# A change to a kernel

A Trainium2 kernel in raw Bass. Each change is traced through the code before it is run; then its result is given, and at the end why.

## The inputs

From the reference program:

~~~python
D_MODEL = 2048
BATCH = 1
SEQ = 512
DEPTH = 1
DEC_BATCH = 8
DEC_SEQ = 8
PAST_LEN = 2048
PAGE_SIZE = 128
HEAD_DIM_A = 64
N_HEADS_A = D_MODEL // 128
N_KV_A = N_HEADS_A // 4
GROUP_A = N_HEADS_A // N_KV_A
WINDOW = 128
ATTN_BLOCK = 128
N_HEADS_R = 8
DK_R = D_MODEL // (4 * N_HEADS_R)
DV_R = 2 * DK_R
RET_CHUNK = 128
PEER_HEADS = 8
N_KEYS = 128
N_EXPERTS = N_KEYS * N_KEYS
PEER_TOPK = 16
D_KEY = 256
D_KEY_HALF = D_KEY // 2
PEER_BLOCK = 128
PLE_DIM = 256
ROPE_THETA = 10000.0
EPS = 1e-6
NEG_INF = -1e30
IN_SIZES = (N_HEADS_A * HEAD_DIM_A, N_KV_A * HEAD_DIM_A, N_KV_A * HEAD_DIM_A,
            N_HEADS_R * DK_R, N_HEADS_R * DK_R, N_HEADS_R * DV_R, N_HEADS_R * DV_R,
            D_MODEL, D_MODEL)
IN_COLS = sum(IN_SIZES)
kernel_name = "hybrid_swa_retention_peer_step"
_drawn_inputs = setup_inputs
def setup_inputs(seed: int = 0) -> dict:
    key = jax.random.key(seed)
    ks = jax.random.split(key, 24)
    f = jnp.float32
    nrm = lambda k, shape, s=1.0: jax.random.normal(k, shape, f) * s
    gain = lambda k, shape: 1.0 + 0.02 * jax.random.normal(k, shape, f)
    return {
        "x_prompt": nrm(ks[0], (BATCH, SEQ, D_MODEL)),
        "x_sample": nrm(ks[1], (DEC_BATCH, DEC_SEQ, D_MODEL)),
        "cache_k_win": nrm(ks[2], (DEPTH, DEC_BATCH, WINDOW, N_KV_A, HEAD_DIM_A)),
        "cache_v_win": nrm(ks[3], (DEPTH, DEC_BATCH, WINDOW, N_KV_A, HEAD_DIM_A)),
        "state_ret": nrm(ks[4], (DEPTH, DEC_BATCH, N_HEADS_R, DK_R, DV_R)),
        "p_prompt": nrm(ks[5], (DEPTH, BATCH, SEQ, PLE_DIM)),
        "p_sample": nrm(ks[6], (DEPTH, DEC_BATCH, DEC_SEQ, PLE_DIM)),
        "ln1": gain(ks[7], (DEPTH, D_MODEL)),
        "w_in": nrm(ks[8], (DEPTH, D_MODEL, IN_COLS), D_MODEL ** -0.5),
        "attn_sinks": nrm(ks[9], (DEPTH, N_HEADS_A), 0.5),
        "ln_ret": gain(ks[10], (DEPTH, N_HEADS_R * DV_R)),
        "w_branch_attn": nrm(ks[11], (DEPTH, N_HEADS_A * HEAD_DIM_A, D_MODEL), (N_HEADS_A * HEAD_DIM_A) ** -0.5),
        "w_branch_ret": nrm(ks[12], (DEPTH, N_HEADS_R * DV_R, D_MODEL), (N_HEADS_R * DV_R) ** -0.5),
        "w_out": nrm(ks[13], (DEPTH, D_MODEL, D_MODEL), D_MODEL ** -0.5),
        "ln2": gain(ks[14], (DEPTH, D_MODEL)),
        "w_peer_query": nrm(ks[15], (DEPTH, D_MODEL, PEER_HEADS * D_KEY), D_MODEL ** -0.5),
        "peer_sub_keys": nrm(ks[16], (DEPTH, 2, N_KEYS, D_KEY_HALF), D_KEY_HALF ** -0.5),
        "peer_u": nrm(ks[17], (DEPTH, N_EXPERTS, D_MODEL), D_MODEL ** -0.5),
        "peer_v": nrm(ks[18], (DEPTH, N_EXPERTS, D_MODEL), PEER_HEADS ** -0.5),
        "ln_ple": gain(ks[19], (DEPTH, D_MODEL)),
        "w_ple_gate": nrm(ks[20], (DEPTH, D_MODEL, D_MODEL), D_MODEL ** -0.5),
        "w_ple_proj": nrm(ks[21], (DEPTH, PLE_DIM, D_MODEL), PLE_DIM ** -0.5),
        "ln_final": gain(ks[22], (D_MODEL,)),
    }
def setup_inputs(seed=0):
    import zlib
    import numpy as np
    out = dict(_drawn_inputs(seed))
    spreads = {}
    factors = {'attn_sinks': 31.979, 'ln_ret': 11.412, 'ln_ple': 200.0, 'ln_final': 22.543, 'ln2': 9.599}
    for name, (base, spread) in spreads.items():
        noise = np.random.default_rng([zlib.crc32(name.encode()), seed]).standard_normal(out[name].shape)
        drawn = base * np.exp(spread * noise) if base else spread * noise
        out[name] = __import__('jax').numpy.asarray(drawn.astype(out[name].dtype))
    for name, factor in factors.items():
        out[name] = (out[name] * factor).astype(out[name].dtype)
    return out
~~~

## The kernel

This version passes the check below. Parts that the changes do not touch are left out, as marked.

~~~python
from contextlib import ExitStack, contextmanager
import numpy as np
import concourse.bass as bass
from concourse import mybir
F32 = mybir.dt.float32
F32R = mybir.dt.float32r
U32 = mybir.dt.uint32
ALU = mybir.AluOpType
ACT = mybir.ActivationFunctionType
AX = mybir.AxisListType
P = 128
D = 2048
KD = D // P
NP_TOK, NB_S, NS_S = 512, 8, 8
T = NP_TOK + NB_S * NS_S
TH = T // 2
TT = 5
ROWS = [P] * 4 + [T - 4 * P]
HA, KVA, DA = 16, 4, 64
HR, DKR, DVR = 8, 64, 128
PH, NK, TOPK = 8, 128, 16
# ... lines 22 to 24 left out
N_FEAT = 28
# ... lines 26 to 28 left out
GR, GA, GB = 0, 8, 24
N_SPILL = 40
# ... lines 31 to 33 left out
B_Q = B_O + KD * 2
B_U = B_Q + KD * 2
# ... lines 36 to 38 left out
GT = 32
NGT = T // GT
# ... lines 41 to 44 left out
XS = TX // NG
GR_X = 4 + XS
# ... lines 47 to 54 stand in the diff
NV = 8 * NG
SKIP = NV
SGRP = 2 * GRP
NS = NG // 2
NVT = KD * NS
G_PUT = (UA + UG) // GRP + 1
# ... lines 61 to 91 left out
class Chain:
    def __init__(self, eng, sem):
        self.eng, self.sem, self.n, self.loops = eng, sem, 0, []
    def did(self, ins):
        ins.then_inc(self.sem, 1)
        self.n += 1
    def wait(self, back=0):
        v = self.n - back
        for reg, per in self.loops:
            v = reg * per + v
        self.eng.wait_ge(self.sem, v)
    @contextmanager
    def loop(self, count, per):
        with self.eng.Fori(0, count) as i:
            start = self.n
            self.loops.append((i, per))
            yield i
            self.loops.pop()
            assert self.n - start == per, (self.n - start, per)
        self.n = start + per * count
def at_step(base, loops, scale=1):
    v = base
    for reg, per in loops:
        v = reg * (per * scale) + v
    return v
def halves(ap):
    return ap.rearrange("p (a b) -> p a b", a=2)
def build(nc, d, o):
    ctx = ExitStack()
    with ctx:
        base = (nc.sbuf_base + 63) // 64 * 64
        limit = base + nc.sbuf_bytes_remaining - 64
        def at(name, shape, dt, offset):
# ... lines 125 to 129 left out
        def run(start, *items):
            out = []
            for name, shape, dt in items:
                out.append(at(name, shape, dt, start))
                size = 4
                for s in shape[1:]:
                    size *= s
                start += (size + 31) // 32 * 32
            return out, start
        TB = T * 4
        (raw, whi, wlo), e = run(0, ("w_raw", [P, 2, 8, P], F32), ("w_hi", [P, 2, 8, P], F32R),
                                 ("w_lo", [P, 2, 8, P], F32R))
        (ones, ident, iota, lns, ln_ret, sink_q, nsink_q, sink_r, nsink_r, sub_k, cdec, rms_m, rstd), e = run(
            e, ("ones", [P, P], F32), ("ident", [P, P], F32), ("iota", [P, P], F32),
            ("lns", [P, 4, KD], F32), ("ln_ret_c", [P, HR], F32), ("sink_q", [P, 8, 2], F32),
            ("nsink_q", [P, 8, 2], F32), ("sink_r", [P, 1], F32), ("nsink_r", [P, 1], F32),
            ("sub_k", [P, 2, NK], F32), ("cdec", [P, 2, 4], F32), ("rms_m", [P, T], F32), ("rstd", [P, T], F32))
# ... lines 147 to 149 left out
        rM = rA + KD * TB
# ... lines 151 to 153 left out
        h_hi = at("h_hi", [P, KD, T], F32R, rH)
        h_lo = at("h_lo", [P, KD, T], F32R, rH + KD * TB)
# ... lines 156 to 167 left out
        (spill, stg), _ = run(rA + 34 * TB, ("spill", [P, 2, T], F32), ("stg", [P, 2, T], F32))
# ... lines 169 to 177 left out
        intra_s = at("intra_s", [P, HR, 64], F32, rS - HR * 64 * 4)
# ... lines 179 to 184 left out
        s0 = [at(f"s0_{t}", [P, NB_S, P], F32, offset) for t, offset in enumerate((rK, rS, rS + 4096, rR))]
        (gn_sq, head_h), _ = run(rZ, ("gn_sq", [P, 2, T], F32), ("head_h", [P, HR, HR], F32))
        gn_g = [at(f"gn_g{u}", [P, 2, T], F32, offset) for u, offset in enumerate((rK, rS))]
# ... lines 188 to 194 left out
        (qf, work, tv, ti, wv, wi, comb, hot, bv, bi, bab, bf, gij, gmx), e = run(
            rM, ("qf", [P, 2, T], F32), ("work", [P, TT, NK], F32), ("tv", [P, TT, 16, TOPK], F32),
            ("ti", [P, TT, 16, TOPK], F32), ("wv", [P, TT, TOPK], F32), ("wi", [P, TT, TOPK], U32),
            ("comb", [P, PH, 256], F32), ("hot", [P, P, TOPK], F32), ("bv", [P, TT, PH, TOPK], F32), ("bi", [P, P], U32),
            ("bab", [P, 2, P], U32), ("bf", [P, 2, P], F32), ("gij", [P, TT, 3, P], F32),
            ("gmx", [P, TT, PH], F32))
        rT_I = rH - 2560
        assert e <= rT_I
        (row_i, act_i, g_sel, sel_x), e = run(
            rT_I, ("row_i", [P, NG, GR_X], U32), ("act_i", [P, NG, GR_X], U32), ("g_sel", [P, NG, GR_X], F32), ("sel_x", [P, TX], F32))
# ... lines 205 to 212 stand in the diff
        assert e <= rT_I
        (fu_a, fu_g, gates), e = run(rM + 2 * SGRP * TD * 4, ("fu_a", [P, GRP, T0_A], F32),
                                     ("fu_g", [P, ND - 2, GRP, GT], F32), ("gates", [P, 2, ND, GRP, GT], F32))
        assert e <= rT_I and 2 * T0_A * GRP * 4 <= 2 * D * 4
        (gl,), _ = run(rZ, ("gl", [P, 2, GRP, TD], F32))
        (raw2, whi2, wlo2, rows, acc), e = run(
# ... lines 219 to 245 left out
        (proj, sg, rms2, rstd2), _ = run(rM, ("proj", [P, KD, T], F32), ("sg", [P, 2, T], F32),
                                         ("rms2", [P, T], F32), ("rstd2", [P, T], F32))
        p_hi = at("p_hi", [P, 2, T], F32R, rZ + 4 * TB)
        p_raw, p_lo = at("p_raw", [P, 2, T], F32, rR), at("p_lo", [P, 2, T], F32R, rR)
        PS = ctx.enter_context(nc.psum_tensor("PS", [P, 8, 512], F32))
        def ring_a(t):
            return PS[:, 2 * (t % 2):2 * (t % 2) + 2, 0:TH]
        def ring_f(t):
            return PS[:, 2 * t:2 * t + 2, 0:TH] if t < 4 else ring_a(t)
        def ring_b(t):
            return PS[:, 4 + 2 * (t % 2):6 + 2 * (t % 2), 0:TH]
        names = """raw0 raw1 hi lo used free_a free_b vt const ones x0 x1 x2 x3 x4 x5 x6 x7 x_again s0 s0_out gn0 gn1 gab0 gab1
            p p_done spill0 spill1 gput0 gput1 out win_out kv_out sp_out chain passed rooted yp
            hk ms rt hf hhi h_done rope tr_k tr_v trf_k trf_v
# ... lines 260 to 267 stand in the diff
        s_raw = [S["raw0"], S["raw1"]]
        s_hi, s_lo, s_used, s_free_a, s_free_b = S["hi"], S["lo"], S["used"], S["free_a"], S["free_b"]
        block = ctx.enter_context(nc.Block())
        @block.sync
        def _(sp):
            def loads(b0, b1, skip=0):
                with sp.Fori(0, (b1 - b0) // 2) as i:
                    for u in range(2):
                        sp.wait_ge(s_lo, i * 2 + (b0 + u - 1))
                        sp.dma_start(raw[:, u].rearrange("p m c -> p (m c)"), d["w"][i * 2 + (b0 + u + skip)]
                                     ).then_inc(s_raw[u], 16)
            def value_load(b, loops=()):
                bl = [(r, 16 * n) for r, n in loops]
                sp.dma_start(v_slot(b)[0].rearrange("p m c -> p (m c)"), d["w"][at_step(v_place(b), bl)]
                             ).then_inc(S[f"v_raw{b % 4}"], 16)
            def gates_in(g):
                u = g % 2
                if g == G_PUT:
                    sp.wait_ge(S["g_ev"], 8 * ND + 2)
                    for q in range(2):
                        sp.wait_ge(S[f"gput{q}"], 16 * (ND // 2))
                    sp.wait_ge(S["index"], 1)
                if g >= G_PUT + 2:
                    sp.wait_ge(S["fuc"], GRP * (g - 1 - G_PUT))
# ... lines 292 to 335 left out
            def values(s, loops=(), more=True, w=TD):
                bl = [(r, 16 * n) for r, n in loops]
# ... lines 338 to 367 left out
            for u in range(2):
                sp.wait_ge(S[f"spill{u}"], 16 * (N_SPILL // 2))
                sp.wait_ge(S["s0_out"], 64)
        @block.gpsimd
        def _(pool):
            const, out = S["const"], S["win_out"]
            pool.dma_start(ones[:], d["ones"]).then_inc(S["ones"], 16)
            pool.dma_start(lns[:], d["lns"]).then_inc(S["ones"], 16)
            for q in range(8):
                pool.dma_start(x[:, 2 * q:2 * q + 2], d["xT"][:, 2 * q:2 * q + 2]).then_inc(S[f"x{q}"], 16)
            for dst, name in ((ident, "ident"), (iota, "iota"), (ln_ret, "ln_ret"), (sink_q, "sink_q"),
                              (sink_r, "sink_r"), (sub_k, "sub_k"), (cdec, "cdec")):
                pool.dma_start(dst[:], d[name]).then_inc(const, 16)
# ... lines 381 to 390 stand in the diff
                pool.dma_start(ck[:, b % 2], d["ckT"][:, b]).then_inc(S[f"ck{b % 2}"], 16)
# ... lines 392 to 395 left out
            pool.dma_start(mask_c[:], d["mask_c"]).then_inc(S["smalls"], 16)
# ... lines 397 to 401 left out
            pool.wait_ge(s_free_a, VA + 2)
# ... lines 403 to 409 stand in the diff
            def states(t):
                pool.dma_start(s0[t][:], d["state"][:, t]).then_inc(S["s0"], 16)
            def new_state(t):
                pool.wait_ge(S["st_sf"], 2 * t + 2)
                pool.dma_start(o["s_smp"][:, t], s0[t][:]).then_inc(S["s0_out"], 16)
            def gates(p):
                for h in (2 * p, 2 * p + 1):
                    pool.dma_start(gn_g[p % 2][:, h % 2], d["spill"][GR + h]).then_inc(S[f"gn{p % 2}"], 16)
            def oa_low(h):
                pool.wait_ge(S["oah"], h + 1)
                nc.gpsimd.tensor_tensor(oa_lo[:, h], o_a[:, h], oa_hi[:, h].bitcast(F32), ALU.subtract
                                        ).then_inc(S["oab"], 1)
            for t in range(N_SPILL):
                pool.wait_ge(s_free_b, t + 1)
                pool.dma_start(d["spill"][t], spill[:, t % 2]).then_inc(S[f"spill{t % 2}"], 16)
# ... lines 425 to 435 left out
                if t == 19:
# ... lines 437 to 443 stand in the diff
                    states(2)
# ... lines 445 to 451 left out
                if t == 33:
                    pool.wait_ge(S["s0_out"], 64)
                    for u in range(2):
                        pool.wait_ge(S[f"spill{u}"], 16 * 4)
# ... lines 456 to 463 left out
            for u in range(2):
                pool.wait_ge(S[f"spill{u}"], 16 * (N_SPILL // 2))
# ... lines 466 to 470 left out
            with pool.Fori(1, KD // 2) as i:
                for u in range(2):
                    pool.wait_ge(S["m_done"], i * 2 + (u - 1))
                    for r in range(2):
                        pool.dma_start(g_ab[:, u, r], d["spill"][i * 2 + (u + (GA if r == 0 else GB))]
                                       ).then_inc(S[f"gab{u}"], 16)
            pool.wait_ge(s_used, B_O)
            pool.dma_start(x[:], d["xT"]).then_inc(S["x_again"], 16)
            def split(b, loops=()):
                pool.wait_ge(s_hi, at_step(b + 1, loops))
                nc.gpsimd.tensor_tensor(wlo[:, b % 2], raw[:, b % 2], whi[:, b % 2].bitcast(F32), ALU.subtract
                                        ).then_inc(s_lo, 1)
            def put(t, loops=(), per=1, more=True):
                bl, tl = [(r, 4 * per) for r in loops], [(r, 2 * per) for r in loops]
                if more:
                    split(B_U + 2 * t + 2, bl)
                    split(B_U + 2 * t + 3, bl)
                pool.wait_ge(s_free_b, at_step(N_SPILL + t + 1, tl))
                pool.dma_start(d["asp"][at_step(t, tl)], gsp[:, t % 2]).then_inc(S[f"asp{t % 2}"], 16)
            pool.wait_ge(s_lo, B_U + 2)
            def puts(t0, n):
                with pool.Fori(0, n // 2) as i:
                    for u in range(2):
                        put(t0 + u, [i])
# ... lines 495 to 502 stand in the diff
            def put_gated(t):
                pool.wait_ge(S["fuc"], t - T_PUT + 1)
# ... lines 505 to 522 left out
            for u in range(2):
                pool.wait_ge(S[f"gput{u}"], 16 * (ND // 2))
# ... lines 525 to 589 left out
        def _(act):
            def split(b, loops=()):
                act.wait_ge(s_raw[b % 2], at_step(16 * (b // 2 + 1), loops, 8))
                if b >= 2:
                    act.wait_ge(s_used, at_step(b - 1, loops))
                nc.scalar.activation(whi[:, b % 2], raw[:, b % 2], ACT.Copy).then_inc(s_hi, 1)
# ... lines 596 to 616 left out
            def relay(n, j):
                for m in range(2):
                    act.dma_start(v_block[n, j, m], w_value[n, j, m]).then_inc(S["relaid"], 16)
# ... lines 620 to 682 left out
            def copy_pts(b):
# ... lines 684 to 688 left out
                nc.scalar.activation(pT[:, b % 2, 0], PS[:, 2, 0:P], ACT.Copy).then_inc(S["bs_tc"], 1)
                nc.scalar.activation(pT[0:64, b % 2, 1], PS[0:64, 2, P:2 * P], ACT.Copy).then_inc(S["bs_tc"], 1)
            def spilled(t):
                if t >= 2:
                    act.wait_ge(S[f"spill{t % 2}"], 16 * (t // 2))
                nc.scalar.activation(halves(spill[:, t % 2]), ring_b(t), ACT.Copy).then_inc(s_free_b, 1)
            def retained(n):
                c, t = n // 4, n % 4
                act.wait_ge(S["rt_o"], n + 1)
                nc.scalar.activation(o_r[:, 2 * t:2 * t + 2, c * P:(c + 1) * P], PS[:, 2:4, 0:P],
                                     ACT.Copy).then_inc(S["ro_c"], 1)
            def retained_s(t):
                act.wait_ge(S["st_o"], t + 1)
                nc.scalar.activation(o_r[:, 2 * t:2 * t + 2, NP_TOK:T], PS[:, 2, 0:P].rearrange(
                    "p (u t) -> p u t", u=2), ACT.Copy).then_inc(S["ro_c"], 1)
# ... lines 704 to 708 left out
            def oa_high(h):
                if h == 0:
                    act.wait_ge(S["st_s"], 8)
                nc.scalar.activation(oa_hi[:, h], o_a[:, h], ACT.Copy).then_inc(S["oah"], 1)
            def swish(p):
                act.wait_ge(S[f"gn{p % 2}"], 32 * (p // 2 + 1))
                nc.scalar.activation(gn_g[p % 2][:], gn_g[p % 2][:], ACT.Silu).then_inc(S["gn_s"], 1)
            def or_high(h):
                act.wait_ge(S["gn_x"], h + 1)
                nc.scalar.activation(or_hi[:, h], o_r[:, h], ACT.Copy).then_inc(S["gn_hi"], 1)
            for s in range(N_SLOT):
                if s:
                    split(2 * N_FEAT + s + 1)
                if s < 32:
                    exps(s)
                elif s < 32 + NB_S:
# ... lines 725 to 732 left out
                    swish(0)
                if s and s % 2 == 0:
# ... lines 735 to 740 stand in the diff
                    copy_pt(s - 1)
                elif s < 33 + NB_S:
# ... lines 743 to 756 left out
            spilled(N_SPILL - 1)
            def weights(b0, n, loops=()):
                with act.Fori(0, n) as j:
                    split(b0, [*loops, (j, 2)])
                    split(b0 + 1, [*loops, (j, 2)])
            with act.Fori(0, KD // 2) as j:
                for u in range(2):
                    act.wait_ge(S[f"gab{u}"], j * 32 + 32)
                    nc.scalar.activation(g_ab[:, u], g_ab[:, u], ACT.Sigmoid).then_inc(S["gsig"], 1)
# ... lines 766 to 771 stand in the diff
                    first_square(1, j - 1)
                if j < KD - 1:
# ... lines 774 to 785 stand in the diff
            unscaled(1, KD - 1)
            first_square(1, KD - 1)
            split(B_Q + 2)
            relay(0, 5)
            first_root(1)
            split(B_Q + 3)
            relay(1, 5)
            with act.Fori(1, NG // 2 - 1) as j:
# ... lines 794 to 797 left out
            for k in range(KD):
# ... lines 799 to 803 left out
                if k == 11:
                    split(B_U + 1)
                    relay(NG - 1, 5)
            def gelu_out(t, loops=()):
                if t >= 2:
                    act.wait_ge(S[f"asp{t % 2}"], at_step(16 * (t // 2), loops, 16))
                nc.scalar.activation(halves(gsp[:, t % 2]), ring_b(t), ACT.Gelu).then_inc(s_free_b, 1)
            def plain(t, loops=(), per=2):
                bl = [(r, 2 * per) for r in loops]
# ... lines 813 to 839 stand in the diff
                              ).then_inc(S["fst"], 16)
            def high(c, loops=(), turn=False, w=TD):
                g, k = c // GRP, c % SGRP
                if turn:
                    act.wait_ge(S["v_used"], at_step(16 * (c // SGRP) - 1 + k // GRP, [(r, 16 * n) for r, n in loops]))
                if k % GRP == 0:
                    act.wait_ge(S[f"gl{g % 2}"], at_step(16 * (g // 2 + 1), [(r, 16 * n) for r, n in loops]))
                nc.scalar.activation(a_hi[:, k, 0:w], gl[:, g % 2, k % GRP, 0:w], ACT.Copy).then_inc(S["ahi"], 1)
            def value_high(b, loops=()):
                bl = [(r, 16 * n) for r, n in loops]
                act.wait_ge(S[f"v_raw{b % 4}"], at_step(16 * (b // 4 + 1), [(r, 4 * n) for r, n in loops], 16))
                if b >= 4:
                    act.wait_ge(S["v_used"], at_step(b - 3, bl))
                elif b < 2:
                    act.wait_ge(s_used, B_PG - 1 + b)
# ... lines 855 to 862 stand in the diff
                    q = (96, 111, 123).index(t)
                    act.wait_ge(S["axpy"], 3 + (TY, 2 * TY, NY)[q])
                    nc.scalar.activation(sum_y[q // 2][:], PS[:, 0:4].rearrange("p b c -> p (b c)"), ACT.Copy
# ... lines 866 to 870 left out
            act.wait_ge(s_used, B_PG)
# ... lines 872 to 941 left out
        def _(dve):
            ch = Chain(dve, S["chain"])
            v = nc.vector
            def split(b, loops=()):
                dve.wait_ge(s_hi, at_step(b + 1, loops))
                v.tensor_tensor(wlo[:, b % 2], raw[:, b % 2], whi[:, b % 2].bitcast(F32), ALU.subtract
                                ).then_inc(s_lo, 1)
# ... lines 949 to 1054 left out
            for k in range(KD):
                scaled_low(0, k)
                if k == 3:
                    split(10)
                if k == 6:
# ... lines 1060 to 1072 stand in the diff
                    keys_turned(t - 2 - KR)
                evicted(t)
# ... lines 1075 to 1217 left out
            def scaled(p):
# ... lines 1219 to 1225 left out
                for h in pair:
                    ch.wait(back=1 - h % 2)
                    v.tensor_tensor(o_r[:, h], o_r[:, h], gn_g[p % 2][:, h % 2], ALU.mult).then_inc(S["gn_x"], 1)
# ... lines 1229 to 1238 left out
            for s in range(N_SLOT):
                if s < 32:
                    a_mask(s)
                elif s < 32 + NB_S:
                    if s == 32:
                        dve.wait_ge(S["smalls"], 48)
                    b_mask(s - 32)
# ... lines 1246 to 1252 stand in the diff
                    retained_s(e // 2)
                h = item(s, S_MEAN, HR)
# ... lines 1255 to 1318 left out
            def query(t, loops=()):
                bl, tl = [(r, 4) for r in loops], [(r, 2) for r in loops]
# ... lines 1321 to 1335 left out
                dve.sem_inc(S["sc_f"], 1)
# ... lines 1337 to 1353 left out
            dve.sem_inc(S["sc_f"], 1)
# ... lines 1355 to 1372 left out
            for tt in range(TT):
# ... lines 1374 to 1397 left out
                v.tensor_tensor(bv[0:n, tt], bv[0:n, tt], gmx[0:n, tt].unsqueeze(2).broadcast_to([n, PH, TOPK]),
                                ALU.subtract).then_inc(S["ft_x"], 1)
# ... lines 1400 to 1413 left out
            for tt, n in enumerate(ROWS):
                dve.wait_ge(S["ft_e"], tt + 1)
                ch.did(v.tensor_reduce(gmx[0:n, tt], bv[0:n, tt], AX.X, ALU.add))
            ch.wait()
            for tt, n in enumerate(ROWS):
                ch.did(v.reciprocal(gmx[0:n, tt], gmx[0:n, tt]))
            ch.wait()
            for tt, n in enumerate(ROWS):
# ... lines 1422 to 1476 stand in the diff
            quarters = [slice(TY * q, TY * q + TY) for q in range(4)]
# ... lines 1478 to 1482 left out
            ch.did(v.tensor_tensor(f_one[:], iota[:], ident[:], ALU.mult))
            ch.did(v.tensor_reduce(sel_x[:], ident[:].rearrange("p (e t) -> p t e", t=TX), AX.X, ALU.add))
# ... lines 1485 to 1537 left out
            ch.did(v.tensor_scalar(m_y[:, of_x], m_y[:, of_x], float(SKIPPED), None, ALU.mult))
            ch.did(v.tensor_copy(each(row_x_f), row_i[:, 0:TX_E // XS, 4:]))
# ... lines 1540 to 1545 stand in the diff
                    both = fu_a[:, k].rearrange("p (b t) -> p b t", b=ND - 2)
                    v.tensor_tensor(both, both, fu_g[:, :, k], ALU.mult).then_inc(S["fuz"], 1)
            def gated(t):
# ... lines 1549 to 1551 left out
                dve.wait_ge(s_free_b, N_SPILL + t + 1)
                b = dense(t) // GT
                both = gsp[:, t % 2, 0:GT * b].rearrange("p (b t) -> p b t", b=b)
                v.tensor_tensor(both, both, gates[:, g % 2, 0:b, k], ALU.mult).then_inc(S["fuc"], 1)
# ... lines 1556 to 1604 left out
            def values(s):
                last = s == NS - 1
# ... lines 1607 to 1710 left out
            def ple(t, loops=(), more=True):
                bl, tl = [(r, 4) for r in loops], [(r, 2) for r in loops]
# ... lines 1713 to 1723 left out
                v.tensor_tensor(x[:, n], x[:, n], proj[:, n], ALU.add).then_inc(S["pas"], 1)
# ... lines 1725 to 1735 left out
        def _(pe):
            mm = nc.tensor.matmul
            def tile(dst, w, slot_k, xh, xl, ks, first, last, at=0):
                slot, m, kt = slot_k
                wh = whi[:, slot].rearrange("p (m k) c -> p m k c", k=kt)
                wl = wlo[:, slot].rearrange("p (m k) c -> p m k c", k=kt)
                for a in range(2):
                    for n, k in enumerate(ks):
                        for r, (w, xx) in enumerate(((wh, xh), (wh, xl), (wl, xh))):
                            ins = mm(dst[:, a], w[:, m, at + n], xx[:, k, a * TH:(a + 1) * TH],
                                     start=first and n == 0 and r == 0,
                                     stop=last and n == len(ks) - 1 and r == 2)
                return ins
# ... lines 1749 to 2076 left out
            def query(t, loops=()):
                pe.wait_ge(s_free_a, at_step(A_Q + t - 1, [(r, 2) for r in loops]))
                if t == 0:
                    for s in range(2):
                        pe.wait_ge(s_lo, B_Q + s + 1)
                        for k in range(8):
                            pe.wait_ge(S["h_done"], 2 * KD + 8 * s + k + 1)
                            ins = tile(ring_a(0), None, (s, 0, 8), h_hi, h_lo, [8 * s + k], s + k == 0, s * k == 7,
                                       at=k)
# ... lines 2086 to 2101 left out
            pe.sem_inc(S["sc_mm"], 1)
# ... lines 2103 to 2109 left out
            def plain(t, loops=()):
                pe.wait_ge(s_free_b, at_step(N_SPILL + t - 1, [(r, 2) for r in loops]))
                full_tile(ring_b(t), B_U + 2 * t, h_hi, h_lo, [(r, 4) for r in loops], None if t or loops else 3 * KD)
            plain(0)
            scores(KD - 1, bank=2)
            pe.wait_ge(S["sc_f"], KD - 1)
# ... lines 2116 to 2121 left out
            for tt, n in enumerate(ROWS):
                pe.wait_ge(S["ft_g"], tt + 1)
                if tt >= 4:
                    pe.wait_ge(S["trf_g"], tt - 3)
                for c in range(3):
                    ins = pe.transpose(PS[:, tt % 4, c * P:c * P + n], gij[0:n, tt, c], ident[0:n, 0:n])
# ... lines 2128 to 2153 stand in the diff
                for f in range(KD):
                    ins = mm(PS[:, f * w // 512, f * w % 512:f * w % 512 + w], sum_y[q // 2][:, f * P:(f + 1) * P], sel[:],
                             start=True, stop=True)
                ins.then_inc(S["gx_t"], 1)
            with pe.Fori(0, (98 - UA - UG) // 2) as i:
                for u in range(2):
                    plain(UA + UG + u, [i])
# ... lines 2161 to 2174 left out
            def values(s, loops=(), w=TD):
                bl, tl = [(r, 16 * n) for r, n in loops], [(r, KD * n) for r, n in loops]
# ... lines 2177 to 2249 left out
def _tables():
# ... lines 2251 to 2261 left out
    t["iota"] = np.tile(np.arange(P, dtype=f), (P, 1))
# ... lines 2263 to 2295 left out
def kernel(**inputs):
# ... lines 2297 to 2315 left out
    def feature_major(a, b, k):
        both = np.concatenate([a.reshape(-1, k * P), b.reshape(-1, k * P)])
# ... lines 2318 to 2338 left out
    d["spill"] = nc.dram_tensor("spill_scr", (N_SPILL, P, T), F32, kind="Internal").ap()
# ... lines 2340 to 2354 left out
~~~

## The check

Each version is built for the chip and then run in the instruction-level simulator with its race detector on. The run must end, and the outputs must be finite and agree with the reference within bounds. A version can fail by a data race, a semaphore race, a deadlock, NaN or inf, wrong values, a read of memory that it has not written, or a refusal by the build. The simulator fills memory that was never written with NaN and refuses most reads of bytes that still belong to an earlier tile.

## Change 1, to the kernel above

~~~diff
--- before.py
+++ after.py
@@ -47,8 +47,9 @@
 NK_G = GR_X * NG
 TD = T - TG
 ND = TD // GT
-UA = 24
-UG = 4 * ND
+UA = 20
+CG = 3
+UG = CG * ND
 B_PG = B_U + 2 * NCHUNK
 N_BLOCKS = B_PG + 36
 W_V = B_U + 2 * NCHUNK
@@ -205,8 +206,8 @@
         assert e <= rH
         (gij_t, oh_cur, oh_j), _ = run(
             rZ, ("gij_t", [P, T, 3], F32), ("oh_cur", [P, 2, GT, 3], F32), ("oh_j", [P, 2, 4, P], F32R))
-        (g_st, oh_i, oh_hi), e = run(rM, ("g_st", [P, 2, NK, GT], F32), ("oh_i", [P, 2, 4, 2, P], F32R),
-                                     ("oh_hi", [P, 2, GT], F32R))
+        (g_st, oh_i, oh_hi, oh_e), e = run(rM, ("g_st", [P, 2, NK, GT], F32), ("oh_i", [P, 2, 4, 2, P], F32R),
+                                           ("oh_hi", [P, 2, GT], F32R), ("oh_e", [P, 2, 4, P], F32))
         assert e <= rT_I
         (a_hi, a_lo, acc_x, row_x), e = run(rM, ("a_hi", [P, SGRP, TD], F32R), ("a_lo", [P, SGRP, TD], F32R),
                                             ("acc_x", [P, D], F32), ("row_x", [P, D], F32))
@@ -260,8 +261,8 @@
             as_mm as_m as_e as_p as_t as_tc as_o as_of bs_mm bs_m bs_e bs_p bs_t bs_tc bs_o bs_of
             rt_mm rt_at rt_qx rt_o rt_of rt_sf ro_c st_mm st_at st_kb st_o st_of st_s st_sf
             gn_h gn_mu gn_dd gn_q gn_v gn_vv gn_rt gn_rs gn_b gn_s gn_x gn_hi gn_done gsig
-            tabf tabr tabn smalls ck0 ck1 cv0 cv1
-            oah oab m_done sc_mm sc_f ft_x ft_e ft_g tr_g trf_g oh g_mm g_ev fgl fgc0 fgc1 fuz fuc fst ahi a_rdy pas asp0 asp1 gl0 gl1
+            tabs smalls ck0 ck1 cv0 cv1
+            oah oab m_done sc_mm sc_f ft_x ft_e ft_g tr_g trf_g oh oh_e ohi g_mm g_ev fgl fgc0 fgc1 fuz fuc fst ahi a_rdy pas asp0 asp1 gl0 gl1
             v_raw0 v_raw1 v_raw2 v_raw3 v_hi v_lo v_used v_free relaid index el0 el1 row0 row1 row2 row3 row4 row5
             a_sel axpy gx_t gx sqd ssq summed sgm xl yd""".split()
         S = {n: ctx.enter_context(nc.semaphore("s_" + n)) for n in names}
@@ -381,10 +382,10 @@
             pool.dma_start(o["kc"], d["cache_k"][:, NS_S:]).then_inc(out, 16)
             pool.dma_start(o["vc"], d["cache_v"][:, NS_S:]).then_inc(out, 16)
             for dst, name in ((mask_p, "mask_p"), (kdec, "kdec")):
-                pool.dma_start(dst[:], d[name]).then_inc(S["tabf"], 16)
+                pool.dma_start(dst[:], d[name]).then_inc(S["tabs"], 16)
             pool.wait_ge(S["h_done"], 2 * KD)
             for dst, name in ((cos_t, "cos"), (sin_t, "sin")):
-                pool.dma_start(dst[:], d[name]).then_inc(S["tabr"], 16)
+                pool.dma_start(dst[:], d[name]).then_inc(S["tabs"], 16)
             def keys(b):
                 if b >= 2:
                     pool.wait_ge(S["bs_mm"], b - 1)
@@ -403,7 +404,7 @@
             pool.dma_start(o["v_new"], stg[:, :, 384:T]).then_inc(S["kv_out"], 16)
             pool.wait_ge(S["rope"], len(ROPE))
             for dst, name in ((cross, "cross"), (intra, "intra")):
-                pool.dma_start(dst[:], d[name]).then_inc(S["tabn"], 16)
+                pool.dma_start(dst[:], d[name]).then_inc(S["tabs"], 16)
             pool.wait_ge(S["tr_v"], len(VALUES))
             for dst, name in ((mask_n, "mask_n"), (mkd, "mkd")):
                 pool.dma_start(dst[:], d[name]).then_inc(S["smalls"], 16)
@@ -437,7 +438,7 @@
                     pool.wait_ge(S["bs_mm"], NB_S)
                     pool.wait_ge(S["kv_out"], 32)
                     states(0)
-                    pool.dma_start(intra_s[:], d["intra_s"]).then_inc(S["tabn"], 16)
+                    pool.dma_start(intra_s[:], d["intra_s"]).then_inc(S["tabs"], 16)
                     pool.wait_ge(S["bs_t"], NB_S)
                     states(1)
                     pool.wait_ge(S["bs_o"], NB_S)
@@ -495,8 +496,8 @@
             puts(0, UA)
             with pool.Fori(0, ND // 2) as i:
                 for u in range(2):
-                    for c in range(4):
-                        put(UA + 4 * u + c, [i], 4)
+                    for c in range(CG):
+                        put(UA + CG * u + c, [i], CG)
                     pool.wait_ge(S["g_ev"], i * 16 + (8 * u + 10))
                     pool.dma_start(d["g_scr"][i * 2 + u], g_st[:, u]).then_inc(S[f"gput{u}"], 16)
             puts(UA + UG, T_PUT - UA - UG)
@@ -735,6 +736,8 @@
                     spilled(s // 2 - 1)
                 if s >= 16:
                     relay(s // 2 - 8, 2 + s % 2)
+                else:
+                    relay(s, 7)
                 if s == 0:
                     values_turned(len(VALUES) - 1)
                 elif s < 33:
@@ -766,6 +769,7 @@
                     split(B_BR + 2 * u + 2, [(j, 4)])
                     relay(j * 2 + u, 4)
                     split(B_BR + 2 * u + 3, [(j, 4)])
+                    relay(j * 2 + u, 6)
             for j in range(KD):
                 if j:
                     act.wait_ge(s_free_a, A_O + j)
@@ -774,12 +778,14 @@
                     split(B_O + 2 + 2 * j)
                     relay(j + KD, 4)
                     split(B_O + 3 + 2 * j)
+                    relay(j + KD, 6)
             for k in range(KD - 1):
                 consumed(1, B_Q - 2, k)
                 unscaled(1, k)
                 if k == 6:
                     split(B_Q)
                     relay(2 * KD - 1, 4)
+                    relay(2 * KD - 1, 6)
             act.wait_ge(s_used, B_Q)
             split(B_Q + 1)
             act.wait_ge(s_free_a, A_Q)
@@ -813,27 +819,51 @@
                 split(B_U + 2 * t + 2, bl)
                 split(B_U + 2 * t + 3, bl)
                 gelu_out(t, [(r, per // 2) for r in loops])
+            def scaled_hot(n, loops=()):
+                b = n // 8
+                l16 = [(r, 16) for r in loops]
+                act.wait_ge(S["oh_e"], at_step(n + 1, l16))
+                act.wait_ge(S["g_mm"], at_step(n + 1, l16))
+                for k in range(4):
+                    t = 4 * (n % 8) + k
+                    nc.scalar.activation(oh_i[:, n % 2, k, 0], oh_e[:, n % 2, k], ACT.Copy,
+                                         scale=oh_hi[:, b % 2, t:t + 1].bitcast(F32))
+                    last = nc.scalar.activation(oh_i[:, n % 2, k, 1], oh_e[:, n % 2, k], ACT.Copy,
+                                                scale=oh_cur[:, b % 2, t, 0:1])
+                last.then_inc(S["ohi"], 1)
             plain(0)
             plain(1)
             for c in range(8):
                 plain(2 + c)
                 relay(N_FEAT + c // 2, c % 2)
-            with act.Fori(0, UA // 2 - 6) as i:
+                relay(KD + c, 7)
+            with act.Fori(0, 2) as i:
                 for u in range(2):
                     plain(10 + u, [i])
+                    relay(i * 2 + (KD + 8 + u), 7)
+            for t in range(14, UA - 3):
+                plain(t)
+                relay(KD + t - 2, 7)
             for tt in range(TT):
                 act.wait_ge(S["ft_x"], tt + 1)
                 nc.scalar.activation(bv[0:ROWS[tt], tt], bv[0:ROWS[tt], tt], ACT.Exp).then_inc(S["ft_e"], 1)
-            plain(UA - 2)
-            plain(UA - 1)
-            for c in range(8):
-                plain(UA + c)
-                relay(N_FEAT + c // 2, 6 + c % 2)
+            for t in range(UA - 3, UA):
+                plain(t)
+                if t == UA - 3:
+                    relay(2 * KD - 1, 7)
+            def gate_chunks(loops=(), last=False):
+                bl, tl = [(r, 4 * CG) for r in loops], [(r, CG) for r in loops]
+                for h in range(4 * CG):
+                    for n in range(1, 16 if last else 17):
+                        if (6 * n - 6) // 8 == h:
+                            scaled_hot(n, loops)
+                    split(B_U + 2 * UA + h + 2, bl)
+                    if h % 2:
+                        gelu_out(UA + h // 2, tl)
+            scaled_hot(0)
             with act.Fori(0, ND // 2 - 1) as i:
-                for c in range(8):
-                    plain(UA + 8 + c, [i], 8)
-                    relay(i * 4 + c // 2, 6 + c % 2)
-            late = [(n, j) for n in range(4 * (ND // 2 - 1), N_FEAT) for j in (6, 7)]
+                gate_chunks([i])
+            gate_chunks([ND // 2 - 1], True)
             def fused_out(g):
                 act.wait_ge(S["fuz"], GRP * (g + 1))
                 act.dma_start(d["asp"][GRP * g:GRP * (g + 1), :, 0:T0_A].rearrange("c p t -> p c t"), fu_a[:]
@@ -855,8 +885,6 @@
                 nc.scalar.activation(v_slot(b)[1], v_slot(b)[0], ACT.Copy).then_inc(S["v_hi"], 1)
             for t in range(UA + UG, NCHUNK - 1):
                 plain(t)
-                for c in range(2 * (t - UA - UG), min(2 * (t - UA - UG) + 2, len(late))):
-                    relay(*late[c])
                 if t - 1 in FUSE_AT:
                     fused_out(FUSE_AT.index(t - 1))
                 if t in (96, 111, 123):
@@ -1060,13 +1088,13 @@
                     evicted(N_H0)
                 if k == 8:
                     split(11)
-            dve.wait_ge(S["tabf"], 32)
+            dve.wait_ge(S["tabs"], 32)
             first = dict(zip(range(6, 13), ((0,), (1, 2), (3,), (4, 5), (6,), (7, 8), (9,))))
             for t in range(N_H0 + 1, N_FEAT):
                 split(2 * t + 2)
                 for f in first.get(t, (t - 1,) if t - 1 in ROPE[10:] else ()):
                     if f == 0:
-                        dve.wait_ge(S["tabr"], 32)
+                        dve.wait_ge(S["tabs"], 64)
                     dve.wait_ge(s_free_a, f + 1)
                     turned(f)
                 if KR <= t - 2 < VR:
@@ -1246,7 +1274,7 @@
                 n = item(s, S_RET, 16)
                 if n is not None:
                     if n == 0:
-                        dve.wait_ge(S["tabn"], 48)
+                        dve.wait_ge(S["tabs"], 64 + 48)
                     retained(n)
                 e = item(s, S_SMP, 8)
                 if e is not None and e % 2 == 0:
@@ -1422,55 +1450,7 @@
                 v.tensor_tensor(gij[0:n, tt, 0].rearrange("p (h k) -> p h k", h=PH), bv[0:n, tt],
                                 gmx[0:n, tt].unsqueeze(2).broadcast_to([n, PH, TOPK]), ALU.mult
                                 ).then_inc(S["ft_g"], 1)
-            for tt, n in enumerate(ROWS):
-                dve.wait_ge(S["tr_g"], tt + 1)
-                v.tensor_copy(gij_t[:, tt * P:tt * P + n], PS[:, tt % 4, 0:384].rearrange("p (c t) -> p t c", c=3)[:, 0:n]
-                              ).then_inc(S["trf_g"], 1)
-            dve.wait_ge(S["trf_g"], TT)
-            def gate_out(b, n, loops=()):
-                u = b % 2
-                if n == 0 and b >= 2:
-                    dve.wait_ge(S[f"gput{u}"], at_step(16 * (b // 2), [(r, 16) for r in loops]))
-                both = PS[:, 2 * (n % 2):2 * (n % 2) + 2].rearrange("p b (q r i) -> p (b q) i r", q=2, r=2)
-                v.tensor_reduce(g_st[:, u, :, 4 * n:4 * n + 4].rearrange("p i q -> p q i"), both, axis=AX.X,
-                                op=ALU.add).then_inc(S["g_ev"], 1)
-            def one_hots(b, loops=()):
-                u, l8 = b % 2, [(r, 16) for r in loops]
-                ch.wait()
-                ch.did(v.tensor_copy(oh_cur[:, u], gij_t[:, bass.ds(at_step(GT * b, [(r, 2 * GT) for r in loops]), GT)]))
-                ch.wait()
-                ch.did(v.tensor_copy(oh_hi[:, u], oh_cur[:, u, :, 0]))
-                ch.wait()
-                ch.did(v.tensor_tensor(oh_cur[:, u, :, 0], oh_cur[:, u, :, 0], oh_hi[:, u].bitcast(F32), ALU.subtract))
-                ch.wait()
-                for n in range(8):
-                    dve.wait_ge(S["g_mm"], at_step(8 * b + n + 1, l8))
-                    if n >= 2:
-                        gate_out(b, n - 2, loops)
-                    elif b:
-                        gate_out(b - 1, n + 6, loops)
-                    for k in range(4):
-                        cur = oh_cur[:, u, 4 * n + k]
-                        ch.did(v.tensor_scalar(oh_j[:, n % 2, k], iota[:], cur[:, 2:3], None, ALU.is_equal))
-                        ch.did(v.tensor_scalar(oh_i[:, n % 2, k, 0], iota[:], cur[:, 1:2],
-                                               oh_hi[:, u, 4 * n + k:4 * n + k + 1].bitcast(F32),
-                                               ALU.is_equal, ALU.mult))
-                        last = v.tensor_scalar(oh_i[:, n % 2, k, 1], iota[:], cur[:, 1:2], cur[:, 0:1],
-                                               ALU.is_equal, ALU.mult)
-                        if k < 3:
-                            ch.did(last)
-                        else:
-                            last.then_inc(S["oh"], 1)
-            dve.sem_inc(S["g_ev"], 2)
-            for b in range(2):
-                one_hots(b)
-            with ch.loop((ND - 2) // 2, 2 * (3 + 8 * 11)) as i:
-                for b in (2, 3):
-                    one_hots(b, [i])
-            for n in (6, 7):
-                dve.wait_ge(S["g_mm"], 8 * ND + n - 5)
-                gate_out(ND - 1, n)
-            dve.wait_ge(S["oh"], TD // 4)
+            dve.wait_ge(S["ft_g"], TT)
             fix = ((slice(0, 64), 4, NP_TOK), (slice(64, P), 3, NP_TOK - P))
             parts = [slice(TX * q, TX * q + TX) for q in range(P // TX)]
             src_x = slice(TD % P, TD % P + TX)
@@ -1540,6 +1520,48 @@
             ch.wait()
             v.tensor_tensor(row_i[:, 0:TX_E // XS, 4:], each(row_x_f), each(m_y[:, of_x]), ALU.add
                             ).then_inc(S["index"], 1)
+            for tt, n in enumerate(ROWS):
+                dve.wait_ge(S["tr_g"], tt + 1)
+                v.tensor_copy(gij_t[:, tt * P:tt * P + n], PS[:, tt % 4, 0:384].rearrange("p (c t) -> p t c", c=3)[:, 0:n]
+                              ).then_inc(S["trf_g"], 1)
+            dve.wait_ge(S["trf_g"], TT)
+            def gate_out(b, n, loops=()):
+                u = b % 2
+                if n == 0 and b >= 2:
+                    dve.wait_ge(S[f"gput{u}"], at_step(16 * (b // 2), [(r, 16) for r in loops]))
+                both = PS[:, 2 * (n % 2):2 * (n % 2) + 2].rearrange("p b (q r i) -> p (b q) i r", q=2, r=2)
+                v.tensor_reduce(g_st[:, u, :, 4 * n:4 * n + 4].rearrange("p i q -> p q i"), both, axis=AX.X,
+                                op=ALU.add).then_inc(S["g_ev"], 1)
+            def one_hots(b, loops=()):
+                u, l8 = b % 2, [(r, 16) for r in loops]
+                ch.wait()
+                ch.did(v.tensor_copy(oh_cur[:, u], gij_t[:, bass.ds(at_step(GT * b, [(r, 2 * GT) for r in loops]), GT)]))
+                ch.wait()
+                ch.did(v.tensor_copy(oh_hi[:, u], oh_cur[:, u, :, 0]))
+                ch.wait()
+                ch.did(v.tensor_tensor(oh_cur[:, u, :, 0], oh_cur[:, u, :, 0], oh_hi[:, u].bitcast(F32), ALU.subtract))
+                ch.wait()
+                numbers = iota[:].unsqueeze(1).broadcast_to([P, 4, P])
+                for n in range(8):
+                    key = lambda s: oh_cur[:, u, 4 * n:4 * n + 4, s].unsqueeze(2).broadcast_to([P, 4, P])
+                    if b or n >= 2:
+                        dve.wait_ge(S["ohi"], at_step(8 * b + n - 1, l8))
+                    v.tensor_tensor(oh_e[:, n % 2], numbers, key(1), ALU.is_equal).then_inc(S["oh_e"], 1)
+                    dve.wait_ge(S["g_mm"], at_step(8 * b + n + 1, l8))
+                    if n >= 2:
+                        gate_out(b, n - 2, loops)
+                    elif b:
+                        gate_out(b - 1, n + 6, loops)
+                    v.tensor_tensor(oh_j[:, n % 2], numbers, key(2), ALU.is_equal).then_inc(S["oh"], 1)
+            dve.sem_inc(S["g_ev"], 2)
+            for b in range(2):
+                one_hots(b)
+            with ch.loop((ND - 2) // 2, 2 * 3) as i:
+                for b in (2, 3):
+                    one_hots(b, [i])
+            for n in (6, 7):
+                dve.wait_ge(S["g_mm"], 8 * ND + n - 5)
+                gate_out(ND - 1, n)
             def fused(g):
                 dve.wait_ge(S["fgl"], 32 * (g + 1))
                 for k in range(GRP):
@@ -2128,26 +2150,26 @@
                 ins.then_inc(S["tr_g"], 1)
             plain(UA - 1)
             pe.sem_inc(S["g_mm"], 2)
-            with pe.Fori(0, UG // 2) as i:
-                for c in range(2):
-                    t = UA + c
-                    pe.wait_ge(s_free_b, i * 2 + (N_SPILL + t - 1))
-                    for s in range(2):
-                        pe.wait_ge(s_lo, i * 4 + (B_U + 2 * t + s + 1))
-                        for k in range(8):
-                            ins = tile(ring_b(t), None, (s, 0, 8), h_hi, h_lo, [8 * s + k], s + k == 0, s * k == 7,
-                                       at=k)
-                            if k == 7:
-                                ins.then_inc(s_used, 1)
-                            if k != 3:
-                                continue
-                            n = 2 * c + s
-                            pe.wait_ge(S["oh"], i * 4 + (n + 1))
-                            pe.wait_ge(S["g_ev"], i * 4 + (n + 1))
-                            for q in range(4):
-                                ins = mm(PS[:, 2 * (n % 2) + q // 2, q % 2 * 256:q % 2 * 256 + 256], oh_j[:, n % 2, q],
-                                         oh_i[:, n % 2, q].rearrange("p r i -> p (r i)"), start=True, stop=True)
-                            ins.then_inc(S["g_mm"], 1)
+            with pe.Fori(0, ND // 2) as i:
+                for h in range(4 * CG):
+                    t, s = UA + h // 2, h % 2
+                    if s == 0:
+                        pe.wait_ge(s_free_b, i * (2 * CG) + (N_SPILL + t - 1))
+                    pe.wait_ge(s_lo, i * (4 * CG) + (B_U + 2 * UA + h + 1))
+                    for k in range(8):
+                        ins = tile(ring_b(t), None, (s, 0, 8), h_hi, h_lo, [8 * s + k], s + k == 0, s * k == 7, at=k)
+                        if k == 7:
+                            ins.then_inc(s_used, 1)
+                        n, due = divmod(8 * h + k - 3, 2 * CG)
+                        if due:
+                            continue
+                        pe.wait_ge(S["oh"], i * 16 + (n + 1))
+                        pe.wait_ge(S["ohi"], i * 16 + (n + 1))
+                        pe.wait_ge(S["g_ev"], i * 16 + (n + 1))
+                        for q in range(4):
+                            ins = mm(PS[:, 2 * (n % 2) + q // 2, q % 2 * 256:q % 2 * 256 + 256], oh_j[:, n % 2, q],
+                                     oh_i[:, n % 2, q].rearrange("p r i -> p (r i)"), start=True, stop=True)
+                        ins.then_inc(S["g_mm"], 1)
             def folded(q):
                 pe.wait_ge(S["gx"], 2 * q + 1)
                 sel, w = (sel_y, TY) if q < 2 else (sel_x, TX)
~~~

### Trace

1. Hunks in order.
- Constants: UA 24→20, CG=3, UG=CG*ND.
- `oh_e` [P,2,4,P] F32 is added after `oh_hi` in rM.
- `tabf`, `tabr`, `tabn` become `tabs`; `oh_e` and `ohi` join. The semaphore count stays the same.
- Pool: four places increment `tabs`; the gate put loop takes CG.
- ACT: relays of j=6 and j=7 move; the plain ranges change; `scaled_hot` and `gate_chunks` are new; `late` goes.
- DVE: waits of 32, 64 and 112 on `tabs`. The index computation moves ahead of the one-hots, behind `ft_g`. One-hots become `oh_e` and `oh_j` by tensor_tensor.
- PE: the gate loop runs ND//2 trips of 12 halves, with 16 gate items per trip.

2. Size. The old `dve.wait_ge(S["oh"], TD // 4)` matches 8 items per block, so TD = 8*ND*4 = 32*ND, which agrees with GT=32. T=576 bounds ND by 18. The literal 98 in `(98 - UA - UG) // 2` stays even for even ND. T_PUT and FUSE_AT are defined in left-out lines.

3. Are all relays still issued once? For j=6: the first ACT loop gives n=0..15, `j + KD` with j=0..14 gives 16..30, and the k==6 line gives 31. For j=7: `relay(s, 7)` gives 0..15, `relay(KD + c, 7)` gives 16..23, the two-trip loop `i * 2 + (KD + 8 + u)` gives 24..27, t=14,15,16 gives 28,29,30, and t==17 gives 31. All 64 are present once, which replaces the old c%2 pairs and `late`.

4. Plain tiles on ACT: 0,1; 2..9; 10..13; 14,15,16; 17,18,19. That is 20 = UA. The exponentials sit after tile 16. PE waits for `ft_g` just before `plain(UA - 1)`. `ft_g` needs `ft_e`, which needs only tiles up to 16, so no cycle shows in printed lines.

5. PE items: `divmod(8 * h + k - 3, 6)`. h=0,k=0 gives (-1,3), skipped. k=3 gives item 0. h=1,k=1 gives item 1. h=11,k=5 gives 90, item 15. Sixteen items arise in 96 steps, matching `i * 16`. `s_lo` steps by 12 and `s_free_b` by 6 per trip, as 6 tiles demand. The PSUM ring parity survives, since 6 is even.

6. ACT strides: bl=12; `split` scales by 8 to 96 = 6 loads of 16 per raw slot. tl=3, scaled by 16, is 48 = three stores per `asp` parity. On the last call loops hold the int 7 if ND=16, and `at_step` works with ints. Pool: per=3 gives 12 and 6. All agree.

7. Does the gate handshake deadlock? Before half 0's split, ACT does items 1 and 2. Item 2 waits `g_mm` ≥ 3, meaning item 0, which runs in half 0 on blocks split in `plain(19)`. In general item n is scaled at h=(6n-6)//8, and PE item n-2 lies in half (6n-9)//8, never later. Those blocks were split two halves before. Item 16, at h=11, needs item 14 (half 10) and `oh_e` 17, which DVE gives once `ohi` ≥ 15. Pool stops at g_ev ≥ 10 after putting tile UA+2, having made lows through half 7. Item 7 is in half 5, so it proceeds. For u=1 item 15 is in half 11, whose low was made in put UA+4. No cycle. The last call omits item 16, and 8*ND items result.

8. Slot reuse. `oh_e` slot n%2 is rewritten after `ohi` ≥ 8b+n-1, meaning item 8b+n-2 was scaled. `oh_i` is rewritten after `g_mm` ≥ n+1, meaning item n-2 was multiplied. `oh_cur` and `oh_hi` of block b-2 are overwritten at block b, after `ohi` reached 8(b-1)+6, so ACT has read all of b-2. ACT's reads of them follow an `oh_e` increment that comes after `ch.wait()`. The chain loop count 2*3 equals three `did` calls per block, twice. These accesses close.

9. Overlap of `oh_e`. Offsets from rM: `g_st` 32768, `oh_i` to 40960, `oh_hi` to 41216, `oh_e` to 45312. `gij` runs from 39552 to 47232, so `oh_e` lies on gij rows. PE's transposes are done, because DVE waits `tr_g` for all tiles first, and the index computation now comes before. The scratch of that computation is declared in left-out lines, so its overlap with `gij_t` cannot be tested.

10. Operands. `scale` takes a [P,1] pointer in SBUF, which the Trainium skill's ScalarE page allows for scale. The outputs are F32R in SBUF. The one-hot tensor_tensor has both inputs in SBUF at partition 0, so no quadrant mismatch.

11. `tabs`. Pool issues mask_p and kdec, each +16 on `tabs`, then `pool.wait_ge(S["h_done"], 2 * KD)`, then cos and sin, again +16 each on `tabs`. DVE, after its `scaled_low(0, k)` loop, does `dve.wait_ge(S["tabs"], 32)`. Before, that wait was on `tabf`, which only the two masks raised. Does anything order the completion of mask_p and kdec before the issue of cos and sin? `h_done` comes from the normalisation phase, and no printed line there waits for the masks. Pool itself waits on neither. Nor does the issue of cos depend on DVE passing the 32 wait: the phase-0 scaling stands before it.

12. So four transfers can be in flight on one semaphore. 16 from kdec plus 16 from cos, or partial counts of all four, reach 32 with mask_p not landed. The Trainium skill's DMA page says that completion is not FIFO per issuing engine, and that two DMAs in flight sharing a semaphore can let the wait pass early. It also asks for one semaphore per in-flight slot. The same queue therefore does not close this.

13. The other thresholds. 64 is the total of the first four, and cross/intra are issued after `rope` reaches its full count, which follows DVE's wait of 64; ordered. 112 is the final total; closed. Only the wait of 32 stays open.

14. Weighing. Loop counts, relays and the handshake agree. The finding is the wait of 32, which different increments can meet. In a timed run the masks probably land long before, so values would be right; a detector reasoning on order should report it. It is met early in the program, ahead of everything changed in the gate stage. The forecast is a semaphore race, with doubt over whether the detector treats one queue's transfers as ordered and whether a left-out line orders the masks.

Verdict before the run: it fails with a semaphore race (chance of passing: 42 in 100).

### Result

The version failed with a semaphore race.

~~~text
SemaphoreRace: Pool (I-1279) increments semaphore 194:s_tabs from 32 to 48 and is not ordered after DVE (I-8095)'s wait for it >= 32, which can be met by Pool (I-1276) (incremented it to 16), Pool (I-1277) (incremented it to 32) and also by Pool (I-1277) (incremented it to 32) and this update: on hardware the wait may pass after either.
~~~

## Trying a fix

Step 11 found this fault. The message's I-1276 and I-1277 are the loads of `mask_p` and `kdec`, I-1279 is likely that of `sin_t`, and I-8095 is DVE's wait for 32 on `s_tabs`. Pool has to await 32 before issuing the rotary loads.

~~~diff
--- before.py
+++ after.py
@@ -385,4 +385,5 @@
                 pool.dma_start(dst[:], d[name]).then_inc(S["tabs"], 16)
             pool.wait_ge(S["h_done"], 2 * KD)
+            pool.wait_ge(S["tabs"], 32)
             for dst, name in ((cos_t, "cos"), (sin_t, "sin")):
                 pool.dma_start(dst[:], d[name]).then_inc(S["tabs"], 16)
~~~

Increments of the rotary loads now come after both that DVE's wait counts. The new wait needs only two loads already issued, so it adds no cycle, and no semaphore name is added. The totals 64 and 112 stay; `rope` likely holds back the later loads. What remains is the moved index computation, whose scratch is left out, and ACT's new one-hot stage, which this early fault may have hidden. Chance of passing: 66 in 100.

The patched version passed the check.

The run confirms that Pool's wait for 32 before the rotary loads closes the race and that the index computation and ACT's one-hot stage pass too; the patched version was not run on a chip. The patch cures the fault, keeps the merged semaphore, and gives up the overlap of the rotary loads with the mask loads. A separate semaphore for the masks would close the race too, but the list may have no room for one: the message numbers `s_tabs` 194, and 61 names follow `tabs`, so if the numbers run in the order of the list the last is 255, and a core has 256 semaphores. "likely that of `sin_t`" is false: "from 32 to 48" is the third load, `cos_t`.

## Why change 1 failed

The deciding rule is in the message and on the Trainium skill's DMA page: nothing orders DMAs across the 16 engines, and a wait on a shared semaphore can pass early, which that page reports as seen on trn2. On a chip the wait for 32 could pass with a mask or decay table that has not landed. How often that would happen was not measured. Before the change, `tabf` was raised by the two mask loads alone, so its 32 was a full total.

The trace in hindsight. The cause named before the run is the one reported, and steps 11 and 12 decided it.

Recounted and matching the code: 64 relays, 20 plain tiles, items 0 to 15 over 96 steps, the 12/6/3 strides, `gij` at 39552 to 47232, and 7 loads giving 112.

The result settles both doubts of step 14: the increments of these transfers on one queue do not count as ordered, and no left-out line orders the masks. The patched version leaves the gate stage as change 1 wrote it, so the handshake of steps 7 and 8 passed the check as it stands, and so did the moved index computation that step 9 could not test. Steps 2 and 9 rested partly on left-out lines, as did step 11's remark on what raises `h_done` and step 13's on what raises `rope`.

To carry over. When several DMA semaphores are merged into one, check for each threshold below the final total that every later increment is issued only after that wait has passed, or after the increments it counts have landed; sharing an issuing queue does not order them.
